# A change to a kernel

A Trainium2 kernel in raw Bass. Each change is traced through the code before it is run; then its result is given, and at the end why.

## The inputs

From the reference program:

~~~python
D_MODEL = 2048
BATCH = 1
SEQ = 256
DEPTH = 1
MIX_WIDTH = D_MODEL
RWKV_WIDTH = MIX_WIDTH // 2
CONV_WIDTH = MIX_WIDTH - RWKV_WIDTH
HEAD_DIM = 64
RWKV_HEADS = RWKV_WIDTH // HEAD_DIM
CONV_GROUPS = CONV_WIDTH // HEAD_DIM
CONV_K = 3
DECAY_LORA = max(32, int(round(1.8 * RWKV_WIDTH ** 0.5 / 32)) * 32)
AAA_LORA = max(32, int(round(1.8 * RWKV_WIDTH ** 0.5 / 32)) * 32)
GATE_LORA = max(32, int(round(0.6 * RWKV_WIDTH ** 0.8 / 32)) * 32)
RWKV_COLS = 3 * RWKV_WIDTH + DECAY_LORA + AAA_LORA + GATE_LORA
CONV_COLS = 3 * CONV_WIDTH
IN_COLS = RWKV_COLS + CONV_COLS
NORM_EPS = 1e-6
GN_EPS = 64e-5
PEER_HEADS = 8
N_KEYS = 128
N_EXPERTS = N_KEYS * N_KEYS
PEER_QUERY_DIM = 256
PEER_HALF = PEER_QUERY_DIM // 2
PEER_TOPK = 16
PEER_TOKEN_BLOCK = 128
kernel_name = 'hybrid_rwkv7_shortconv_peer_layer'
_drawn_inputs = setup_inputs
def setup_inputs(seed: int = 0) -> dict:
    key = jax.random.key(seed)
    ks = jax.random.split(key, 32)
    L, D = DEPTH, D_MODEL
    nrm = lambda k, shape, std: jax.random.normal(k, shape, jnp.float32) * std
    return {
        'x': nrm(ks[0], (BATCH, SEQ, D), 1.0),
        'c': nrm(ks[1], (BATCH, D), 1.0),
        'ada_w': nrm(ks[2], (L, D, 6 * D), 0.5 * D ** -0.5),
        'ada_b': nrm(ks[3], (L, 6 * D), 0.01),
        'pre_mix_w': 1.0 + nrm(ks[4], (L, D), 0.02),
        'post_mix_w': 1.0 + nrm(ks[5], (L, D), 0.02),
        'w_in': nrm(ks[6], (L, D, IN_COLS), D ** -0.5),
        'rwkv_mix': jax.random.uniform(ks[7], (L, RWKV_COLS), jnp.float32),
        'w0': -1.0 + nrm(ks[8], (L, RWKV_WIDTH), 0.5),
        'w_up': nrm(ks[9], (L, DECAY_LORA, RWKV_WIDTH), 0.1),
        'a0': nrm(ks[10], (L, RWKV_WIDTH), 0.1),
        'a_up': nrm(ks[11], (L, AAA_LORA, RWKV_WIDTH), 0.5 * AAA_LORA ** -0.5),
        'g_up': nrm(ks[12], (L, GATE_LORA, RWKV_WIDTH), GATE_LORA ** -0.5),
        'k_k': 0.85 + nrm(ks[13], (L, RWKV_WIDTH), 0.05),
        'k_a': 1.0 + nrm(ks[14], (L, RWKV_WIDTH), 0.05),
        'r_k': nrm(ks[15], (L, RWKV_HEADS, HEAD_DIM), 0.1),
        'ln_x_w': 1.0 + nrm(ks[16], (L, RWKV_WIDTH), 0.02),
        'ln_x_b': nrm(ks[17], (L, RWKV_WIDTH), 0.01),
        'conv_w': nrm(ks[18], (L, CONV_K, CONV_WIDTH), CONV_K ** -0.5),
        'conv_norm_w': 1.0 + nrm(ks[19], (L, CONV_WIDTH), 0.02),
        'w_out': nrm(ks[20], (L, MIX_WIDTH, D), MIX_WIDTH ** -0.5),
        'pre_ffn_w': 1.0 + nrm(ks[21], (L, D), 0.02),
        'post_ffn_w': 1.0 + nrm(ks[22], (L, D), 0.02),
        'w_q': nrm(ks[23], (L, D, PEER_HEADS * PEER_QUERY_DIM), D ** -0.5),
        'sub_keys_1': nrm(ks[24], (L, PEER_HEADS, N_KEYS, PEER_HALF), PEER_HALF ** -0.5),
        'sub_keys_2': nrm(ks[25], (L, PEER_HEADS, N_KEYS, PEER_HALF), PEER_HALF ** -0.5),
        'expert_u': nrm(ks[26], (L, N_EXPERTS, D), D ** -0.5),
        'expert_v': nrm(ks[27], (L, N_EXPERTS, D), (PEER_HEADS * PEER_TOPK) ** -0.5),
    }
def setup_inputs(seed=0):
    import zlib
    import numpy as np
    out = dict(_drawn_inputs(seed))
    spreads = {}
    factors = {'k_k': 2.943, 'ln_x_w': 3.373, 'ln_x_b': 5.758, 'post_ffn_w': 8.0}
    for name, (base, spread) in spreads.items():
        noise = np.random.default_rng([zlib.crc32(name.encode()), seed]).standard_normal(out[name].shape)
        drawn = base * np.exp(spread * noise) if base else spread * noise
        out[name] = __import__('jax').numpy.asarray(drawn.astype(out[name].dtype))
    for name, factor in factors.items():
        out[name] = (out[name] * factor).astype(out[name].dtype)
    return out
~~~

## The kernel

This version passes the check below. Parts that the changes do not touch are left out, as marked.

~~~python
from contextlib import ExitStack
import math
import numpy as np
import concourse.bass as bass
from concourse import mybir
ALU = mybir.AluOpType
ACT = mybir.ActivationFunctionType
AX = mybir.AxisListType
F32 = mybir.dt.float32
I32 = mybir.dt.int32
U32 = mybir.dt.uint32
BF16 = mybir.dt.bfloat16
P = 128
D = 2048
T = 256
TB = T // P
KC = D // P
# ... lines 18 to 21 left out
GROUP = 512
# ... lines 23 to 25 left out
R, K, V, B, C, X_ = range(6)
# ... lines 27 to 35 left out
HEADS, TOPK, NKEYS = 8, 16, 128
KTOP = HEADS * TOPK
# ... lines 38 to 51 left out
class Steps:
    def __init__(self, sem, names, lead=False):
        self.sem, self.names, self.per = sem, names.split(), len(names.split())
        assert len(set(self.names)) == self.per
        self.lead = self.per if lead else 0
        self.next = 0
    def at(self, name, i=0):
        return i * self.per + (self.lead + self.names.index(name) + 1)
    def done(self, ins, name):
        assert self.names[self.next % self.per] == name, (self.names[self.next % self.per], name)
# ... lines 62 to 68 stand in the diff
        ps = ctx.enter_context(nc.psum_tensor("ps", [P, 4096], F32))
        top = [0]
        def take(n):
            a = top[0]
            top[0] += n
            assert top[0] <= arena_size, top[0]
            return a
        def view(a, *shape):
            n = int(np.prod(shape))
            v = arena[:, a:a + n]
            if len(shape) == 2:
                v = v.rearrange("p (a b) -> p a b", a=shape[0])
            if len(shape) == 3:
                v = v.rearrange("p (a b c) -> p a b c", a=shape[0], b=shape[1])
            return v
        def new(*shape):
            return view(take(int(np.prod(shape))), *shape)
        def sem(name):
            return ctx.enter_context(nc.semaphore(name))
        def bank(b, lo=0, hi=512):
            return ps[:, b * 512 + lo:b * 512 + hi]
# ... lines 90 to 96 left out
        ident, ones = new(P), new(P)
        front_at = take(0)
# ... lines 99 to 101 left out
        cst = new(4)
# ... lines 103 to 105 left out
        gcol = new(2, KC)
        ss, lns, rstd = new(16), new(16), new(16)
        modt = new(KC)
        ring_at = take(0)
# ... lines 110 to 162 left out
        dense_at = arena_size - NKEYS * T
        half_at = [dense_at, dense_at + NKEYS * P]
        dense = view(dense_at, TB, NKEYS, P)
        top[0] = ring_at
        tile_at = [take(KU * P), take(KU * P)]
        top[0] = max(top[0], ring_at + SL)
# ... lines 169 to 171 left out
        repl = new(D // 4)
        cand = new(2, TOPK * TOPK)
        hot = [view(repl_at, 4, P), view(repl_at + 4 * P, 4, P)]
        eq = new(2 * TOPK, TOPK)
        topv, pos, hi_u, lo_u, hi_f, lo_f = (new(2, TOPK) for _ in range(6))
        iota, minus_p = new(P), new(1)
        iota16 = iota[:, 0:TOPK]
        gsum, grec = new(HEADS), new(HEADS)
        idx = new(TB, KTOP)
        idx2T = new(T)
        ident_h = new(P // 2).bitcast(BF16)
        idx1_h = [new(KTOP // 2).bitcast(BF16) for _ in range(TB)]
        actv, wv = new(TB, KTOP), new(TB, KTOP)
        assert take(0) <= ring_at + 3 * SL
        row_at = take(0)
        u_row = [new(GU) for _ in range(UROWS)]
        tile_at += [take(KU * P), take(KU * P)]
# ... lines 189 to 204 stand in the diff
        x_in, cols_in, keys_in, lw_in = sem("x_in"), sem("cols_in"), sem("keys_in"), sem("lora_up_in")
        consts = sem("constants_ready")
        z_out = sem("z_evacuated")
        stored = sem("out_stored")
# ... lines 209 to 232 left out
        a2 = Steps(sem("act_output"), "gw1 ln exp sqx0 ln0 exp0 sqx1 ln1 exp1 " + ACT_H + " rows")
        v2 = Steps(sem("vec_output"), "s2a s2 ga1 sq0 sq1 mx0 mx1 m5 ga2 xn0 xn1 " + VEC_H)
        p2 = Steps(sem("pe_output"), "gate1 " + " ".join(f"tr{k}" for k in range(0, KC, 2)) + " rows")
# ... lines 236 to 245 left out
        u_land = [sem(f"u_row_landed{s}") for s in range(UROWS)]
        u_dot = sem("u_row_multiplied")
        tile_land = [sem(f"u_tile_landed{s}") for s in range(len(u_tile))]
        tile_ps, tile_out = sem("u_tile_product"), sem("u_tile_evacuated")
        idxT_ps, idxT_out = sem("second_keys_turned"), sem("second_keys_evacuated")
# ... lines 251 to 260 stand in the diff
        NADA = (VECS - 2) * KC
        def early_tile(q):
            n = q % ADA_SLOTS
            return (ring[:, WSLOTS + n, :], land[WSLOTS + n]) if n < 2 else (early[:, n - 2, :], early_land[n - 2])
        def early_free(eng, q):
            g, pos = divmod(q, EPOS)
# ... lines 267 to 272 stand in the diff
        def _(sp):
            for q in range(2 * KC):
                if q >= ADA_SLOTS:
                    early_free(sp, q - ADA_SLOTS)
                dst, landed = early_tile(q)
                sp.dma_start(dst, ada[q]).then_inc(landed, 16)
                if q in (3, 11):
                    c = slice(q // 11 * SL // 2, (q // 11 + 1) * SL // 2)
                    for m in range(WSLOTS):
                        sp.dma_start(ring[:, m, c], w_in[m][:, c]).then_inc(land[m], 16)
            for q in range(2):
                early_free(sp, 2 * KC - 2 + q)
                sp.dma_start(ring[:, WSLOTS + q, :], ada[2 * KC + q]).then_inc(land[WSLOTS + q], 16)
            sp.wait_ge(p0.sem, p0.at("tr14"))
            sp.dma_start(lw.rearrange("p a b -> p (a b)"), lora_up[0]).then_inc(lw_in, 16)
            for t in range(3):
                m = WSLOTS + t
                sp.wait_ge(w_used, m - WSLOTS + 1)
                sp.dma_start(ring[:, m % WSLOTS, :], w_in[m]).then_inc(land[m % WSLOTS], 16)
            def round_loads(i, last):
                if not last:
                    sp.wait_ge(pn.sem, pn.at("g", i))
                    sp.dma_start(lw.rearrange("p a b -> p (a b)"), tile_of(lora_up, i + 1)).then_inc(lw_in, 16)
                for t in range(8):
                    if t < 6 and not last:
                        sp.wait_ge(w_used, i * 6 + (LORA + 6 + t - WSLOTS + 1))
                        s = (LORA + t) % WSLOTS
                        sp.dma_start(ring[:, s, :], tile_of(w_in, i * 6 + (LORA + 6 + t))).then_inc(land[s], 16)
                    if last and t < 6:
                        sp.wait_ge(w_used, LORA + 6 * PAIRS - WSLOTS + t + 1)
                        s = (LORA + t) % WSLOTS
                        sp.dma_start(ring[:, s, :], w_tail[t]).then_inc(land[s], 16)
                    if t < 6 or not last:
                        sp.wait_ge(ada_used, i * 8 + (2 + t - 1))
                        s = WSLOTS + t % 2
                        sp.dma_start(ring[:, s, :], tile_of(ada, i * 8 + (2 * KC + 2 + t))).then_inc(land[s], 16)
# ... lines 309 to 313 left out
            for e in (vm, am, pm, gm):
                sp.wait_ge(e.sem, PAIRS * e.per)
            sp.dma_start(xs[:, :, :], x.rearrange("(b p) n -> p b n", p=P)).then_inc(x_in, 16)
            sp.dma_start(kv.rearrange("p a b -> p (a b)"), keys).then_inc(keys_in, 16)
            for n in range(6, 22):
                m = LORA + 6 * PAIRS + n
                sp.wait_ge(w_used, m - WSLOTS + 1)
                sp.dma_start(ring[:, m % WSLOTS, :], w_tail[n]).then_inc(land[m % WSLOTS], 16)
            def query_tile(q):
                sp.dma_start(q_slot[q % len(q_slot)], w_tail[22 + q]).then_inc(q_land[q % len(q_slot)], 16)
            def product_tile(j):
                sp.dma_start(u_tile[j % len(u_tile)].rearrange("p a b -> p (a b)"), u_dense[j]).then_inc(tile_land[j % len(u_tile)], 16)
            sp.wait_ge(w_used, WOUT + 16)
            sp.wait_ge(ada_used, NADA)
            sp.wait_ge(m_out, 8)
            for q in range(4):
                query_tile(q)
            rows_of = lambda a: a.rearrange("(b p) n -> p b n", p=P)
            sp.wait_ge(v2.sem, v2.at("mx1"))
            sp.dma_start(rows_of(out), xs[:, :, :]).then_inc(stored, 16)
            for q in range(4, 10):
                sp.wait_ge(w_used, WOUT + 16 + 6 + q - 3)
                query_tile(q)
                if 5 <= q < 9:
                    product_tile(q - 5)
# ... lines 339 to 351 stand in the diff
        def _(pool):
            nconst = [0]
            def const(ins):
# ... lines 355 to 358 left out
            for t in (ident, lmask[:, :, :], m0T, bones):
# ... lines 360 to 364 left out
            for v, n in ((1e-6, 0), (64e-5, 1), (1e-12, 2), (0.0, 3)):
                const(nc.gpsimd.memset(cst[:, n:n + 1], v))
# ... lines 367 to 371 left out
            const(nc.gpsimd.affine_select(out=ident, in_=ident, compare_op=ALU.not_equal, fill=1.0, base=0,
# ... lines 373 to 446 left out
            with pool.Fori(0, 3) as it:
                for half in range(2):
                    pool_round(it * 2 + half, False)
            pool_round(6, False)
            pool_round(7, True)
            def gather(row, table, b, k, landed):
                nc.gpsimd.indirect_dma_start(
                    out=row, out_offset=None, in_=table[:, :],
                    in_offset=bass.IndirectOffsetOnAxis(ap=i32(idx[:, b, k:k + 1]), axis=0)).then_inc(landed, 16)
            pool.wait_ge(w_used, WOUT + 16 + 2)
# ... lines 457 to 462 stand in the diff
                    pool.wait_ge(picked, n // (2 * TOPK) + 1)
# ... lines 464 to 484 stand in the diff
        def _(act):
            act.dma_start(colp, cols).then_inc(cols_in, 16)
            act.dma_start(xn[:, :, :], x.rearrange("(b p) n -> p b n", p=P)).then_inc(x_in, 16)
            act.wait_ge(cols_in, 16)
            a0.done(nc.scalar.activation(tmp16, colp[:, C_C:C_C + KC], ACT.Exp, scale=-1.0), "expc")
            act.wait_ge(x_in, 16)
            for b in range(TB):
                a0.done(nc.scalar.activation(ring_junk(b), xn[:, b, :], ACT.Square, accum_out=ss[:, b:b + 1]), f"sq{b}")
            act.wait_ge(consts, NCONST)
            act.wait_ge(a0.sem, a0.at("sq1"))
            a0.done(nc.scalar.activation(lns[:, 0:2], ss[:, 0:2], ACT.Ln, bias=cst[:, 0:1], scale=1.0 / D), "ln")
            act.wait_ge(a0.sem, a0.at("ln"))
            a0.done(nc.scalar.activation(rstd[:, 0:2], lns[:, 0:2], ACT.Exp, scale=-0.5), "exp")
            for k in range(0, KC, 2):
                act.wait_ge(p0.sem, p0.at(f"tr{k}"))
                a0.done(nc.scalar.activation(hT[:, k:k + 2, :], bank3((k // 2) % 4, 2), ACT.Copy), f"e{k}")
            for k in range(KC):
                act.wait_ge(v0.sem, v0.at(f"n{k // EK}"))
                act.wait_ge(a0.sem, a0.at(f"e{k - k % 2}"))
                a0.done(nc.scalar.activation(hT[:, k, :], hT[:, k, :], ACT.Identity,
                                             bias=modc[:, 1, k:k + 1], scale=s1c[:, k:k + 1]), f"h{k}")
            def z_copy(m, dst):
                act.wait_ge(w_used, m + 1)
                nc.scalar.activation(dst, bank(6 + z_bank[0] % 2, 0, T), ACT.Copy).then_inc(z_out, 1)
                z_bank[0] += 1
            def z_copy_first(m, dst):
                act.wait_ge(w_used, m + 1)
                nc.scalar.activation(dst, bank(m, 0, T), ACT.Copy).then_inc(z_out, 1)
# ... lines 513 to 613 left out
            for g in range(4):
                act.wait_ge(w_used, WOUT + 4 * (g + 1))
                for b in range(TB):
                    if g or b:
                        act.wait_ge(m_sq, 2 * g + b)
                    nc.scalar.activation(junk[:, 0:GROUP], bank(OUT_BANKS[g][b]), ACT.Square, accum_out=ss[:, b * 4 + g:b * 4 + g + 1]).then_inc(m_sq, 1)
# ... lines 620 to 633 left out
            for k in ACT_K:
                act.wait_ge(p2.sem, p2.at(f"tr{k - k % 2}"))
                a2.done(nc.scalar.activation(h2T[:, k, :], bank(k // 2, k % 2 * T, k % 2 * T + T), ACT.Identity,
                                             bias=modc[:, 3, k:k + 1], scale=s2c[:, k:k + 1]), f"h{k}")
            for g in range(4):
                act.wait_ge(w_used, WOUT + 16 + 4 * (g + 1))
                for h in range(2):
                    nc.scalar.activation(qT[:, 4 * g + 2 * h:4 * g + 2 * h + 2, :], bank3(2 * (g % 2) + h, 2), ACT.Copy).then_inc(q_out, 1)
                if g == 0:
                    act.wait_ge(p2.sem, p2.at("rows"))
                    a2.done(nc.scalar.activation(junk[:, 0:GU], ps[:, 2048:2048 + GU], ACT.Copy), "rows")
                if g == 0:
                    act.wait_ge(stored, 16)
                for b in range(TB):
                    act.wait_ge(sc_ps, 2 * g + b + 1)
                    nc.scalar.activation(scores[b][:, 4 * g:4 * g + 4, :], bank3(4 + 2 * (g % 2) + b, 4), ACT.Copy).then_inc(sc_out, 1)
            for j in range(NKEYS):
                act.wait_ge(tile_ps, j + 1)
                if j == (junk_at - half_at[1]) // P:
                    act.wait_ge(u_dot, EARLY)
                if j == NKEYS - D // P:
                    act.wait_ge(picked, 8)
                nc.scalar.activation(dense[:, :, j, :], bank(5 + j % 2, 0, T).rearrange("p (b t) -> p b t", b=TB), ACT.Copy).then_inc(tile_out, 1)
            act.wait_ge(idxT_ps, 1)
            nc.scalar.activation(idx2T, bank(7, 0, T), ACT.Copy).then_inc(idxT_out, 1)
            for c in range(2 * 4):
                b, g = divmod(c, 4)
                act.wait_ge(gates, c + 1)
                gv = gate[:, b, g * 2 * TOPK:(g + 1) * 2 * TOPK]
                nc.scalar.activation(gv, gv, ACT.Exp).then_inc(ar, 1)
# ... lines 664 to 711 stand in the diff
            def columns(v, out_bank, at):
                for k in range(KC):
                    last = mm(bank(out_bank, at + k, at + k + 1), v[:, k * P:(k + 1) * P], ones[:, 0:1], start=True, stop=True)
                return last
            pe.wait_ge(consts, NCONST)
            def direct(g):
# ... lines 718 to 724 left out
                for v in range(2):
                    for c in range(EK):
                        last = mm(bank(6 + g % 2, v * EK + c, v * EK + c + 1), tile[:, v * EW + c * P:v * EW + (c + 1) * P], silu_c[:, 0:1],
# ... lines 728 to 812 left out
            def pe_round(i, par, last_round):
# ... lines 814 to 836 left out
                def turned(b, t, name):
# ... lines 838 to 964 left out
            def rows(col, banks):
                for k in range(KC):
                    last = mm(bank(banks[k // 4], k % 4 * P, k % 4 * P + P), col[:, k:k + 1].broadcast_to([P, P]), ident, start=True, stop=True)
                return last
# ... lines 969 to 991 left out
            def score(g):
                pe.wait_ge(q_out, 2 * (g + 1))
                if g == 0:
                    pe.wait_ge(keys_in, 16)
                    pe.wait_ge(a2.sem, a2.at("rows"))
# ... lines 997 to 1006 left out
            for g in range(4):
# ... lines 1008 to 1010 left out
                if g == 0:
                    p2.done(h_rows(0, 2048), "rows")
# ... lines 1013 to 1015 left out
            h_rows(1, GU).then_inc(h_ps, 1)
            pe.wait_ge(sc_out, 2 * 4)
            for j in range(NKEYS):
                pe.wait_ge(tile_land[j % len(u_tile)], 16 * (j // len(u_tile) + 1))
                if j >= 2:
                    pe.wait_ge(tile_out, j - 1)
                for k in range(KU):
                    last = mm(bank(5 + j % 2, 0, T), u_tile[j % len(u_tile)][:, k, :], h2T[:, k, :], start=(k == 0), stop=(k == KU - 1))
                last.then_inc(tile_ps, 1)
            pe.wait_ge(picked, 2 * 4)
            for b in range(TB):
# ... lines 1027 to 1037 stand in the diff
                    pe.wait_ge(tile_out, NKEYS)
                else:
                    pe.wait_ge(picked_out, 4 * (q - 1))
                pe.wait_ge(hot_out, 2 * q + 2)
                for i in range(4):
# ... lines 1043 to 1083 stand in the diff
            tt, ts, stt = V.tensor_tensor, V.tensor_scalar, V.scalar_tensor_tensor
            dve.wait_ge(a0.sem, a0.at("expc"))
            v0.done(ts(tmp16, tmp16, 1.0, None, ALU.add), "den")
            dve.wait_ge(v0.sem, v0.at("den"))
            v0.done(V.reciprocal(tmp16, tmp16), "rec")
# ... lines 1089 to 1091 left out
            def ada_tile(dst, slot, k):
                if k == 0:
                    ins = ts(dst, ring[:, slot, :], silu_c[:, 0:1], None, ALU.mult)
                else:
                    ins = stt(dst, ring[:, slot, :], silu_c[:, k:k + 1], dst, ALU.mult, ALU.add)
                ins.then_inc(ada_used, 1)
            def early_sums(g, lo, hi):
                for pos in range(lo, hi):
# ... lines 1100 to 1132 left out
            for n in range(LORA):
                dve.wait_ge(z_out, n + 1)
                if n == 0:
                    V.memset(zl[:, :, 0:1], 0.0).then_inc(zl_zero, 1)
# ... lines 1137 to 1149 left out
            def next_a(j, par, first=False):
# ... lines 1151 to 1158 left out
                for n, (name, src, d, mx, o) in enumerate((("zr", "dr", dr, MIX_R, zr), ("zk", "dk", dk, MIX_K, zk), ("zv", "dv", dv, MIX_V, zv))):
                    dve.wait_ge(gn.sem, gn.at(src, j))
# ... lines 1161 to 1189 left out
            def reduce_half(h, i):
                dve.wait_ge(mod_sum, i + h)
                V.tensor_reduce(modt[:, h * KC // 2:(h + 1) * KC // 2], ps[:, 1024:2048].rearrange("p (a b) -> p a b", b=P),
                                AX.X, ALU.add).then_inc(mod_red, 1)
            def vec_round(i, par, last):
# ... lines 1195 to 1257 left out
                if par and not last:
                    reduce_half(1, i)
                    dve.wait_ge(mod_red, i + 3)
                    V.tensor_copy(mod_row(i), modt).then_inc(mod_out, 1)
# ... lines 1262 to 1286 left out
            dve.wait_ge(x_in, 32)
# ... lines 1288 to 1318 left out
            def route(b, g, between=lambda: None):
# ... lines 1320 to 1339 left out
                tt(gb, topv[:, :, :], topv[:, :, 0:1].broadcast_to([P, 2, TOPK]), ALU.subtract).then_inc(gates, 1)
# ... lines 1341 to 1354 left out
                stt(i32(idx[:, b, own]), idx1f[:, b, own], float(NKEYS), idx2f[:, b, own], ALU.mult, ALU.add).then_inc(picked, 1)
# ... lines 1356 to 1364 left out
            def dots(lo, hi):
                for n in range(lo, hi):
                    b, k = divmod(n, KTOP)
                    if n == EARLY:
                        dve.wait_ge(h_ps, 1)
                    row = u_row[n % UROWS]
                    dve.wait_ge(u_land[n % UROWS], 16 * (n // UROWS + 1))
                    h = junk[:, 0:GU] if n < EARLY else ps[:, b * GU:(b + 1) * GU]
                    stt(row, row, 1.0, h, ALU.mult, ALU.mult, accum_out=actv[:, b, k:k + 1]).then_inc(u_dot, 1)
            def pick(q):
                dve.wait_ge(y_ps, q + 1)
                for i in range(4):
                    t = 4 * q + i
                    keyed = bank(5 + q % 2, i * P, (i + 1) * P)
                    stt(keyed, iota, idx2T[:, t:t + 1], keyed, ALU.is_equal, ALU.mult, accum_out=val1T[:, t:t + 1]).then_inc(picked_out, 1)
            dve.wait_ge(w_used, WOUT + 16 + 2)
            r(V.tensor_copy(ident_h, ident))
            dve.wait_ge(numbers, 2)
            route(0, 0)
            dve.wait_ge(a2.sem, a2.at("rows"))
            ndot, calls = [0], [0]
            def some_dots():
                calls[0] += 1
                if calls[0] % 14 % 4 != 3:
                    dots(ndot[0], ndot[0] + 2)
                    ndot[0] += 2
            for c in range(1, 8):
# ... lines 1392 to 1463 stand in the diff
FILL_AT = dict(atr=2, ktr=4, Xt0=5, T1_1=6, X1=7, Xt1=9, T1_2=10, X2=11, Xt2=13, T1_3=14, X3=15, Xt3=17, T1_4=18, X4=19, Xt4=21, T1_5=22, X5=24,
               qp=26, f=28, s2=30, s3=32, y=34, wa=38, end=48)
OUT_AT = dict(atr=0, ktr=0, Xt0=0, T1_1=1, X1=2, Xt1=2, T1_2=3, X2=4, Xt2=4, T1_3=5, X3=6, Xt3=6, T1_4=7, X4=8, Xt4=8, T1_5=9, X5=10,
              qp=10, f=11, s2=12, s3=12, y=12, wa=13, end=14)
TILES_AT = {"T1_1": 0, "T1_2": 1, "T1_3": 1, "T1_4": 2, "T1_5": 2, "qp": 3, "f": 3, "y": 4, "wa": 4, "end": 6}
KU = 7
# ... lines 1470 to 1483 stand in the diff
    import concourse.bacc as bacc
    from concourse.bass_utils import run_bass_kernel_spmd as run
    f = lambda a: np.asarray(a)
    as_cols = lambda v: v.reshape(-1, P).T
# ... lines 1488 to 1490 left out
    ab = f(ada_b)[0].reshape(VECS, D)
# ... lines 1492 to 1494 left out
    per = [mix[0:RW], mix[RW:2 * RW], mix[2 * RW:3 * RW], f(w0)[0], f(a0)[0], f(k_k)[0], f(k_a)[0], f(r_k)[0].reshape(-1),
           f(ln_x_w)[0], f(ln_x_b)[0], f(conv_w)[0, 0], f(conv_w)[0, 1], f(conv_w)[0, 2], f(conv_norm_w)[0],
           np.zeros(RW, np.float32), np.zeros(RW, np.float32)]
    pp = np.stack([as_cols(v) for v in per], 2).reshape(P, PAIRS * PC)
    cols = np.concatenate([as_cols(f(pre_mix_w)[0]), as_cols(f(pre_ffn_w)[0]), as_cols(f(post_mix_w)[0]), as_cols(f(post_ffn_w)[0]),
                           *(as_cols(ab[v]) for v in VEC_ORDER), as_cols(f(c)[0]), as_cols(lmix), np.zeros((P, 1), np.float32), pp], 1)
    ada = f(ada_w)[0].reshape(KC, P, VECS, D).transpose(2, 0, 1, 3)[list(VEC_ORDER)]
    ada = np.concatenate([ada[:2].reshape(2, EPOS, 2, P, EG, EW).transpose(4, 1, 3, 2, 0, 5).reshape(2 * KC, P, D),
                          ada[2:].reshape((VECS - 2) * KC, P, D)])
    def tiles(w, width, order=tuple(range(KC))):
        n = w.shape[1] // width
        return w.reshape(KC, P, n, width)[list(order)].reshape(TILES, KT, P, n, width).transpose(3, 0, 2, 1, 4).reshape(n * TILES, P, KT * width)
    lw = np.zeros((D, 384), np.float32)
    lw[:, :288] = wi[:, lora0:lora0 + 288]
    six = np.concatenate([wi[:, :lora0], wi[:, lora0 + 288:]], 1).reshape(D, 6, PAIRS, P).transpose(0, 2, 1, 3).reshape(D, 6 * PAIRS * P)
    w_main = np.concatenate([lw, six], 1).reshape(KC, P, WOUT, P).transpose(2, 1, 0, 3).reshape(WOUT, P, KC * P)
    up = np.zeros((4, P, RW), np.float32)
    up[0, 0:64] = f(w_up)[0]
    up[1, 64:P] = f(a_up)[0]
    up[2] = f(g_up)[0, 0:P]
# ... lines 1515 to 1527 stand in the diff
    for name, a in arrays.items():
        ins["in_" + name] = np.ascontiguousarray(a)
        aps.append(nc.dram_tensor("in_" + name, a.shape, F32, kind="ExternalInput").ap())
    out = nc.dram_tensor("out_0", (T, D), F32, kind="ExternalOutput").ap()
    build_layer(nc, *aps, out)
    r = run(nc, [ins], core_ids=[0])
    return r.results[0]["out_0"].reshape(1, T, D)
~~~

## The check

Each version is built for the chip and then run in the instruction-level simulator with its race detector on. The run must end, and the outputs must be finite and agree with the reference within bounds. A version can fail by a data race, a semaphore race, a deadlock, NaN or inf, wrong values, a read of memory that it has not written, or a refusal by the build. The simulator fills memory that was never written with NaN and refuses most reads of bytes that still belong to an earlier tile.

## Change 1, to the kernel above

~~~diff
--- before.py
+++ after.py
@@ -62,7 +62,7 @@
         self.next += 1
         return ins.then_inc(self.sem, 1)
 def build_layer(nc, x, cols, ada, w_in, w_tail, lora_up, keys,
-                u_dense, u_rows, expert_v, out):
+                u_dense, u_rows, v_dense, v_rows, out):
     with ExitStack() as ctx:
         arena_size = 53200
         arena = ctx.enter_context(nc.sbuf_tensor("arena", [P, arena_size], F32))
@@ -189,16 +189,15 @@
         assert take(0) <= dense_at, (take(0), dense_at)
         u_tile = [view(a, KU, P) for a in tile_at]
         gate, idx1f, idx2f = (view(front_at + n * TB * KTOP, TB, KTOP) for n in range(3))
-        val1T = view(front_at + 3 * TB * KTOP, T)
-        diag = [view(front_at + 3 * TB * KTOP + T + n * P, P) for n in range(2)]
+        val1T, wT = (view(front_at + (3 + n) * TB * KTOP, T) for n in range(2))
         q_slot = [ring[:, 7, :], view(yT_at, D), view(yT_at + D, D), gw1]
-        total = [view(half_at[0] + b * D, D) for b in range(TB)]
-        v_at = [0, D, ring_at] + [row_at + n * D for n in range(4)] + [half_at[0] + (TB + n) * D for n in range(6)]
-        V_EARLY, V_TILE = 7, 3
-        assert row_at + 4 * D <= dense_at and v_at[-1] + D <= half_at[1] and 2 * D <= TB * D
-        v_row = [view(a, D) for a in v_at]
-        xf = view(half_at[1], TB, D)
-        gw2, ff = view(half_at[1] + TB * D, D), view(half_at[1] + (TB + 1) * D, D)
+        total = [view(b * GU, GU) for b in range(TB)]
+        v_row = [view(TB * GU, GU)] + [u_row[(n + TB * KTOP - UROWS) % UROWS] for n in range(UROWS)]
+        pick_w = [eq.rearrange("p (a b) c -> p a (b c)", a=4), view((TB + 1) * GU, 4, P)]
+        assert (TB + 1) * GU + 4 * P <= KC * T
+        gw2, xf = view(half_at[0], D), view(half_at[0] + D, TB, D)
+        ff = [view(half_at[0] + (TB + 1) * D, D), view(half_at[1], D)]
+        squares = view(half_at[1] + D, D)
         land = [sem(f"slot_landed{s}") for s in range(RING)]
         early_land = [sem(f"early_landed{s}") for s in range(ADA_SLOTS - 2)]
         w_used, ada_used = sem("weight_tile_used"), sem("ada_tile_used")
@@ -251,10 +250,14 @@
         spread, hot_out = sem("first_keys_spread"), sem("one_hot_ready")
         y_ps, picked_out = sem("key_rows_ready"), sem("products_picked")
         valT_ps = sem("picked_products_turned")
+        turned, turn_out = sem("one_hot_turned"), sem("turned_one_hot_evacuated")
+        wT_ps, wT_out = sem("weights_turned"), sem("turned_weights_evacuated")
+        pool_w, vec_w = sem("weighted_one_hot_by_pool"), sem("weighted_one_hot_by_vec")
+        token_ps, token_out = sem("token_weights_ready"), sem("token_weights_evacuated")
         v_land = [sem(f"v_row_landed{s}") for s in range(len(v_row))]
-        v_sum, d_sum = sem("v_row_summed"), sem("v_row_summed_by_pe")
-        diag_out, merged = sem("diagonal_ready"), sem("pe_sums_merged")
+        v_sum = sem("v_row_summed")
         gw2_ps, gw2_out = sem("gate2_rows"), sem("gate2_rows_evacuated")
+        gated = sem("sums_gated")
         fin_v, fin_a, gelu_done, wv_done = sem("vec_final"), sem("act_final"), sem("gelu_done"), sem("weights_ready")
         act_done = sem("activations_ready")
         block = ctx.enter_context(nc.Block())
@@ -267,6 +270,8 @@
             if pos == 0:
                 eng.wait_ge(p0.sem, p0.at(f"w{g}"))
             eng.wait_ge(v0.sem, v0.at(f"d{g}_{pos}_1_1"))
+        def sums(b):
+            return ps[:, b * 5 * GROUP:b * 5 * GROUP + KU * P]
         def tile_of(a, n):
             return a[n] if isinstance(n, int) else a[bass.ds(n, 1)].rearrange("a p n -> p (a n)")
         @block.sync
@@ -339,13 +344,15 @@
             for j in range(4, NKEYS):
                 sp.wait_ge(tile_ps, j - 3)
                 product_tile(j)
-            sp.wait_ge(y_ps, T // 4)
-            sp.wait_ge(stored, 16)
-            sp.dma_start(xf[:, :, :], rows_of(out)).then_inc(x_in, 16)
+            for j in range(NKEYS, 2 * NKEYS):
+                sp.wait_ge(tile_ps, j - 3)
+                sp.dma_start(u_tile[j % len(u_tile)].rearrange("p a b -> p (a b)"), v_dense[j - NKEYS]).then_inc(tile_land[j % len(u_tile)], 16)
+                if j - 4 == NKEYS + (TB + 1) * D // P:
+                    sp.wait_ge(stored, 16)
+                    sp.dma_start(xf[:, :, :], rows_of(out)).then_inc(x_in, 16)
             for tb in range(TB):
-                for h in range(2):
-                    c = slice(h * D // 2, (h + 1) * D // 2)
-                    sp.wait_ge(fin_v, 4 * tb + 2 * (h + 1))
+                for h, c in enumerate(OUT_COLS):
+                    sp.wait_ge(fin_v, 2 * tb + h + 1)
                     sp.dma_start(out[tb * P:(tb + 1) * P, c], xf[:, tb, c]).then_inc(stored, 16)
             sp.wait_ge(stored, 16 * (2 * TB + 1))
         @block.gpsimd
@@ -457,6 +464,15 @@
             nc.gpsimd.iota(iota, [[1, P]], base=0, channel_multiplier=0, allow_small_or_imprecise_dtypes=True).then_inc(numbers, 1)
             nc.gpsimd.iota(minus_p, [[1, 1]], base=0, channel_multiplier=-1, allow_small_or_imprecise_dtypes=True).then_inc(numbers, 1)
             pool.wait_ge(w_used, WOUT + 16 + 5)
+            def weigh(q):
+                if q == 0:
+                    pool.wait_ge(wT_out, 1)
+                if q >= 2:
+                    pool.wait_ge(token_ps, q - 1)
+                for i in range(4):
+                    t = 4 * q + i
+                    nc.gpsimd.tensor_scalar(pick_w[q % 2][:, i, :], iota, idx2T[:, t:t + 1], wT[:, t:t + 1],
+                                            ALU.is_equal, ALU.mult).then_inc(pool_w, 1)
             for n in range(TB * KTOP):
                 b, k = divmod(n, KTOP)
                 if k % (2 * TOPK) == 0:
@@ -464,21 +480,19 @@
                 if n >= UROWS:
                     pool.wait_ge(u_dot, n - UROWS + 1)
                 gather(u_row[n % UROWS], u_rows, b, k, u_land[n % UROWS])
+                if n >= WEIGH_AT:
+                    weigh(n - WEIGH_AT)
             for n in range(TB * KTOP):
                 b, k = divmod(n, KTOP)
                 if n == 0:
                     pool.wait_ge(tile_ps, NKEYS)
-                if n == V_TILE:
-                    pool.wait_ge(u_dot, TB * KTOP)
-                if n == V_EARLY:
-                    pool.wait_ge(y_ps, P // 4)
-                if n >= len(v_row):
-                    before = n - len(v_row)
-                    if on_pe(before):
-                        pool.wait_ge(d_sum, pe_rows(before) + 1)
-                    else:
-                        pool.wait_ge(v_sum, before - pe_rows(before) + 1)
-                gather(v_row[n % len(v_row)], expert_v, b, k, v_land[n % len(v_row)])
+                elif n < len(v_row):
+                    pool.wait_ge(u_dot, TB * KTOP - UROWS + n)
+                else:
+                    pool.wait_ge(v_sum, n - len(v_row) + 1)
+                gather(v_row[n % len(v_row)], v_rows, b, k, v_land[n % len(v_row)])
+                if TB * KTOP - WEIGH_AT + n < P // 4:
+                    weigh(TB * KTOP - WEIGH_AT + n)
         def ring_junk(b):
             return yT.rearrange("p a b -> p (a b)")[:, b * D:(b + 1) * D]
         @block.scalar
@@ -664,48 +678,61 @@
             def one_hot(q):
                 act.wait_ge(spread, q + 1)
                 if q >= 2:
-                    act.wait_ge(y_ps, q - 1)
+                    act.wait_ge(turned, q - 1)
                 h = hot[q % 2].rearrange("p a b -> p (a b)")
-                nc.scalar.activation(h, bank(q % 2), ACT.Abs, bias=minus_p).then_inc(hot_out, 1)
+                nc.scalar.activation(h, bank(0), ACT.Abs, bias=minus_p).then_inc(hot_out, 1)
                 act.wait_ge(hot_out, 2 * q + 1)
                 nc.scalar.activation(h, h, ACT.Relu, bias=ones[:, 0:1], scale=-1.0).then_inc(hot_out, 1)
-            def diagonal(b, m):
-                d = b * PE_ROWS[0] + m
-                if d >= 2:
-                    act.wait_ge(d_sum, d - 1)
-                k = 3 * m + 2
-                nc.scalar.activation(diag[d % 2], ident, ACT.Copy, scale=wv[:, b, k:k + 1]).then_inc(diag_out, 1)
+            def by_token(q):
+                b, t = divmod(4 * q, P)
+                return dense[:, b, :, t:t + 4]
+            def keep_turned(q):
+                act.wait_ge(turned, q + 1)
+                nc.scalar.activation(by_token(q), bank(7).rearrange("p (t k) -> p k t", t=4), ACT.Copy).then_inc(turn_out, 1)
+            def keep_weights(q):
+                act.wait_ge(token_ps, q + 1)
+                nc.scalar.activation(by_token(q), bank(token_bank(q)).rearrange("p (t k) -> p k t", t=4), ACT.Copy).then_inc(token_out, 1)
             def gelu(b):
                 act.wait_ge(act_done, b + 1)
                 nc.scalar.activation(wv[:, b, :], actv[:, b, :], ACT.Gelu).then_inc(gelu_done, 1)
-            def norm(b, ready, count):
-                act.wait_ge(ready, count)
-                if b:
-                    act.wait_ge(fin_v, 4 * b)
-                nc.scalar.activation(ff, total[b], ACT.Square, accum_out=ss[:, 12 + b:13 + b]).then_inc(fin_a, 1)
-                act.wait_ge(fin_a, 3 * b + 1)
-                nc.scalar.activation(lns[:, 12 + b:13 + b], ss[:, 12 + b:13 + b], ACT.Ln, bias=cst[:, 0:1], scale=1.0 / D).then_inc(fin_a, 1)
-                act.wait_ge(fin_a, 3 * b + 2)
+            def square(src, col, w):
+                nc.scalar.activation(squares[:, 0:w], src, ACT.Square, accum_out=ss[:, col:col + 1]).then_inc(fin_a, 1)
+            def norm(b, n):
+                act.wait_ge(fin_a, n)
+                nc.scalar.activation(ss[:, 14 + b:15 + b], ss[:, 8 + b:9 + b], ACT.Identity, bias=ss[:, 12 + b:13 + b]).then_inc(fin_a, 1)
+                act.wait_ge(fin_a, n + 1)
+                nc.scalar.activation(lns[:, 12 + b:13 + b], ss[:, 14 + b:15 + b], ACT.Ln, bias=cst[:, 0:1], scale=1.0 / D).then_inc(fin_a, 1)
+                act.wait_ge(fin_a, n + 2)
                 nc.scalar.activation(rstd[:, 12 + b:13 + b], lns[:, 12 + b:13 + b], ACT.Exp, scale=-0.5).then_inc(fin_a, 1)
-            for q in range(P // 4 + 1):
+            for q in range(T // 4):
+                if q == P // 4 + 3:
+                    gelu(0)
                 one_hot(q)
-            gelu(0)
-            act.wait_ge(wv_done, 1)
-            for m in range(PE_ROWS[0]):
-                if P // 4 + 1 + m < T // 4:
-                    one_hot(P // 4 + 1 + m)
-                if m == P // 4 + 4:
-                    gelu(1)
-                diagonal(0, m)
-            act.wait_ge(wv_done, 2)
-            for m in range(PE_ROWS[1]):
-                if m == 4:
-                    norm(0, merged, 2)
-                    act.wait_ge(gw2_ps, 1)
-                    nc.scalar.activation(gw2[:, 0:3 * GROUP], ps[:, 2 * GROUP:5 * GROUP], ACT.Copy).then_inc(gw2_out, 1)
-                    nc.scalar.activation(gw2[:, 3 * GROUP:], bank(7), ACT.Copy).then_inc(gw2_out, 1)
-                diagonal(1, m)
-            norm(1, v_sum, TB * KTOP - sum(PE_ROWS))
+                if q:
+                    keep_turned(q - 1)
+                if q > P // 4 + LAG:
+                    keep_weights(q - P // 4 - LAG - 1)
+            keep_turned(T // 4 - 1)
+            for q in range(P // 4 - LAG - 1, P // 4):
+                keep_weights(q)
+            gelu(1)
+            nc.scalar.preload_act_table_set("natural_log_exp_and_others")
+            for q in range(P // 4, T // 4):
+                keep_weights(q)
+            act.wait_ge(gw2_ps, 1)
+            nc.scalar.activation(gw2[:, 0:3 * GROUP], ps[:, 2 * GROUP:5 * GROUP], ACT.Copy).then_inc(gw2_out, 1)
+            nc.scalar.activation(gw2[:, 3 * GROUP:], bank(7), ACT.Copy).then_inc(gw2_out, 1)
+            act.wait_ge(tile_ps, 2 * NKEYS)
+            act.wait_ge(v_sum, KTOP)
+            square(sums(0), 8, KU * P)
+            act.wait_ge(fin_a, 1)
+            square(total[0], 12, GU)
+            norm(0, 2)
+            square(sums(1), 9, KU * P)
+            act.wait_ge(fin_a, 6)
+            act.wait_ge(v_sum, TB * KTOP)
+            square(total[1], 13, GU)
+            norm(1, 7)
         @block.tensor
         def _(pe):
             mm = nc.tensor.matmul
@@ -1027,11 +1054,11 @@
                 last = nc.tensor.transpose(bank(7, b * P, (b + 1) * P), idx2f[:, b, :], ident)
             last.then_inc(idxT_ps, 1)
             def spread_keys(q):
-                if q >= 2:
-                    pe.wait_ge(hot_out, 2 * q - 3)
+                if q >= 1:
+                    pe.wait_ge(hot_out, 2 * q - 1)
                 for i in range(4):
                     b, t = divmod(4 * q + i, P)
-                    last = mm(bank(q % 2, i * P, (i + 1) * P), ident_h[:, t:t + 1].broadcast_to([P, P]), idx1_h[b], start=True, stop=True)
+                    last = mm(bank(0, i * P, (i + 1) * P), ident_h[:, t:t + 1].broadcast_to([P, P]), idx1_h[b], start=True, stop=True)
                 last.then_inc(spread, 1)
             def key_rows(q):
                 if q < 2:
@@ -1043,41 +1070,60 @@
                     b, t = divmod(4 * q + i, P)
                     last = mm(bank(5 + q % 2, i * P, (i + 1) * P), hot[q % 2][:, i, :], dense[:, b, :, t], start=True, stop=True)
                 last.then_inc(y_ps, 1)
-            def turn_products(b, to):
+            def turn_one_hot(q):
+                pe.wait_ge(turn_out, q) if q else pe.wait_ge(idxT_out, 1)
+                for i in range(4):
+                    last = nc.tensor.transpose(bank(7, i * P, (i + 1) * P), hot[q % 2][:, i, :], ident)
+                last.then_inc(turned, 1)
+            def turn_products(b):
                 pe.wait_ge(picked_out, (b + 1) * P)
-                nc.tensor.transpose(bank(to, 0, P), val1T[:, b * P:(b + 1) * P], ident).then_inc(valT_ps, 1)
-            def diagonal_row(b, m):
-                n = b * KTOP + 3 * m + 2
-                pe.wait_ge(diag_out, b * PE_ROWS[0] + m + 1)
-                pe.wait_ge(v_land[n % len(v_row)], 16 * (n // len(v_row) + 1))
-                for c in range(4):
-                    last = mm(bank(SUM_BANKS[b][c]), diag[(b * PE_ROWS[0] + m) % 2], v_row[n % len(v_row)][:, c * GROUP:(c + 1) * GROUP],
-                              start=(m == 0), stop=(m == PE_ROWS[b] - 1))
-                last.then_inc(d_sum, 1)
+                nc.tensor.transpose(bank(1 - b, 2 * P, 3 * P), val1T[:, b * P:(b + 1) * P], ident).then_inc(valT_ps, 1)
+            def turn_weights(b):
+                pe.wait_ge(wv_done, b + 1)
+                nc.tensor.transpose(bank(1 - b, 3 * P, 4 * P), wv[:, b, :], ident).then_inc(wT_ps, 1)
+            def token_weights(q):
+                if q < P // 4:
+                    pe.wait_ge(pool_w, 4 * (q + 1))
+                    pe.wait_ge(token_out, q) if q else None
+                    pe.wait_ge(turn_out, q + 1)
+                else:
+                    pe.wait_ge(vec_w, 4 * (q - P // 4 + 1))
+                    pe.wait_ge(token_out, q - 1)
+                    pe.wait_ge(turn_out, q + 1)
+                for i in range(4):
+                    b, t = divmod(4 * q + i, P)
+                    last = mm(bank(token_bank(q), i * P, (i + 1) * P), dense[:, b, :, t], pick_w[q % 2][:, i, :], start=True, stop=True)
+                last.then_inc(token_ps, 1)
             pe.wait_ge(u_dot, KTOP)
             spread_keys(0)
-            for q in range(P // 4):
-                spread_keys(q + 1)
-                key_rows(q)
-            pe.wait_ge(idxT_out, 1)
-            turn_products(0, 7)
-            for q in range(P // 4, T // 4):
+            for q in range(T // 4):
                 if q + 1 < T // 4:
                     spread_keys(q + 1)
                 key_rows(q)
+                turn_one_hot(q)
                 if q == P // 4:
-                    pe.wait_ge(u_dot, TB * KTOP)
-                    pe.wait_ge(act_done, 1)
-                diagonal_row(0, q - P // 4)
-            turn_products(1, 0)
-            for m in range(P // 4, PE_ROWS[0]):
-                diagonal_row(0, m)
-            pe.wait_ge(act_done, 2)
-            for m in range(PE_ROWS[1]):
-                diagonal_row(1, m)
-                if m == 1:
-                    pe.wait_ge(merged, 2)
-                    rows(gcol[:, 1, :], SUM_BANKS[0]).then_inc(gw2_ps, 1)
+                    turn_products(0)
+                if q == P // 4 + 3:
+                    turn_weights(0)
+                if q >= P // 4 + LAG:
+                    token_weights(q - P // 4 - LAG)
+            turn_products(1)
+            for q in range(P // 4 - LAG, P // 4):
+                token_weights(q)
+            turn_weights(1)
+            for q in range(P // 4, T // 4):
+                token_weights(q)
+            pe.wait_ge(token_out, T // 4)
+            for j in range(NKEYS):
+                s = (NKEYS + j) % len(u_tile)
+                pe.wait_ge(tile_land[s], 16 * ((NKEYS + j) // len(u_tile) + 1))
+                w = u_tile[s].rearrange("p a b -> p (a b)")
+                for b in range(TB):
+                    for lo, hi in ((0, GROUP), (GROUP, KU * P)):
+                        last = mm(sums(b)[:, lo:hi], dense[:, b, j, :], w[:, lo:hi], start=(j == 0), stop=(j == NKEYS - 1))
+                last.then_inc(tile_ps, 1)
+                if j == D // P - 1:
+                    rows(gcol[:, 1, :], (2, 3, 4, 7)).then_inc(gw2_ps, 1)
         @block.vector
         def _(dve):
             V = nc.vector
@@ -1392,72 +1438,83 @@
                 route(c // 4, c % 4, some_dots)
             dots(ndot[0], LATE)
             ndot[0] = LATE
-            def activations(b, at):
+            def activations(b):
+                dve.wait_ge(u_dot, (b + 1) * KTOP)
                 dve.wait_ge(valT_ps, b + 1)
-                tt(actv[:, b, :], bank(at, 0, P), actv[:, b, :], ALU.add).then_inc(act_done, 1)
+                tt(actv[:, b, :], bank(1 - b, 2 * P, 3 * P), actv[:, b, :], ALU.add).then_inc(act_done, 1)
             def weights(b):
                 dve.wait_ge(gelu_done, b + 1)
                 tt(wv[:, b, :], wv[:, b, :], gate[:, b, :], ALU.mult).then_inc(wv_done, 1)
-                dve.wait_ge(wv_done, b + 1)
+            def keep_weights(b):
+                dve.wait_ge(wT_ps, b + 1)
+                V.tensor_copy(wT[:, b * P:(b + 1) * P], bank(1 - b, 3 * P, 4 * P)).then_inc(wT_out, 1)
+            def weigh(q):
+                if q == P // 4:
+                    dve.wait_ge(wT_out, 2)
+                dve.wait_ge(token_ps, q - 1)
+                for i in range(4):
+                    t = 4 * q + i
+                    ts(pick_w[q % 2][:, i, :], iota, idx2T[:, t:t + 1], wT[:, t:t + 1], ALU.is_equal, ALU.mult).then_inc(vec_w, 1)
             nsum = [0]
-            def add_row(b, k):
-                n = b * KTOP + k
-                if on_pe(n):
-                    return
+            def add_row():
+                n = nsum[0]
+                b, k = divmod(n, KTOP)
                 dve.wait_ge(v_land[n % len(v_row)], 16 * (n // len(v_row) + 1))
                 row, w = v_row[n % len(v_row)], wv[:, b, k:k + 1]
                 if k == 0:
+                    dve.wait_ge(wv_done, b + 1)
                     ts(total[b], row, w, None, ALU.mult).then_inc(v_sum, 1)
                 else:
-                    dve.wait_ge(v_sum, nsum[0])
+                    dve.wait_ge(v_sum, n)
                     stt(total[b], row, w, total[b], ALU.mult, ALU.add).then_inc(v_sum, 1)
                 nsum[0] += 1
-            def merge(b):
-                dve.wait_ge(d_sum, sum(PE_ROWS[:b + 1]))
-                dve.wait_ge(v_sum, nsum[0])
-                at = 0
-                for lo, hi in ((2, 5), (7, 8)) if b == 0 else ((0, 2), (5, 7)):
-                    c = slice(at, at + (hi - lo) * GROUP)
-                    tt(total[b][:, c], ps[:, lo * GROUP:hi * GROUP], total[b][:, c], ALU.add).then_inc(merged, 1)
-                    at = c.stop
-                dve.wait_ge(merged, 2 * (b + 1))
+            def times_gate(b, half):
+                if half:
+                    dve.wait_ge(v_sum, (b + 1) * KTOP)
+                    tt(ff[b][:, KU * P:], total[b], gw2[:, KU * P:], ALU.mult).then_inc(gated, 1)
+                else:
+                    dve.wait_ge(tile_ps, 2 * NKEYS)
+                    dve.wait_ge(gw2_out, 2)
+                    tt(ff[b][:, 0:KU * P], sums(b), gw2[:, 0:KU * P], ALU.mult).then_inc(gated, 1)
             def finish(b):
-                dve.wait_ge(fin_a, 3 * b + 3)
-                dve.wait_ge(gw2_out, 2)
+                dve.wait_ge(fin_a, 5 * (b + 1))
+                dve.wait_ge(gated, 2 * (b + 1))
                 dve.wait_ge(x_in, 48)
-                for h in range(2):
-                    c = slice(h * D // 2, (h + 1) * D // 2)
-                    stt(ff[:, c], total[b][:, c], rstd[:, 12 + b:13 + b], gw2[:, c], ALU.mult, ALU.mult).then_inc(fin_v, 1)
-                    dve.wait_ge(fin_v, 4 * b + 2 * h + 1)
-                    tt(xf[:, b, c], xf[:, b, c], ff[:, c], ALU.add).then_inc(fin_v, 1)
+                for c in OUT_COLS:
+                    stt(xf[:, b, c], ff[b][:, c], rstd[:, 12 + b:13 + b], xf[:, b, c], ALU.mult, ALU.add).then_inc(fin_v, 1)
             dve.wait_ge(idxT_out, 1)
-            for q in range(P // 4):
+            for q in range(T // 4):
                 pick(q)
                 if q in (2, 4):
                     gate_sums(q // 2 - 1)
-                more = 2 if q % 8 in (1, 4, 6) else 1
-                dots(ndot[0], ndot[0] + more)
-                ndot[0] += more
-            activations(0, 7)
+                if q == P // 4:
+                    activations(0)
+                if q == P // 4 + 3:
+                    weights(0)
+                if q == P // 4 + 4:
+                    keep_weights(0)
+                if q >= P // 4 or q % 4:
+                    dots(ndot[0], min(ndot[0] + 1, TB * KTOP))
+                    ndot[0] = min(ndot[0] + 1, TB * KTOP)
             dots(ndot[0], TB * KTOP)
-            weights(0)
-            for m in range(P // 4):
-                pick(P // 4 + m)
-                for k in range(3 * m, 3 * m + 3):
-                    add_row(0, k)
-            for k in range(3 * P // 4, KTOP):
-                if k == 102:
-                    activations(1, 0)
-                if k == 110:
-                    weights(1)
-                add_row(0, k)
-            merge(0)
-            for k in range(KTOP):
-                if k == 12:
-                    finish(0)
-                if k == 3 * PE_ROWS[1] + 9:
-                    merge(1)
-                add_row(1, k)
+            activations(1)
+            add_row()
+            weights(1)
+            add_row()
+            keep_weights(1)
+            for q in range(P // 4, T // 4):
+                weigh(q)
+                if q % 3 == 2:
+                    add_row()
+            while nsum[0] < TB * KTOP - 8:
+                add_row()
+            times_gate(0, 0)
+            times_gate(0, 1)
+            times_gate(1, 0)
+            finish(0)
+            while nsum[0] < TB * KTOP:
+                add_row()
+            times_gate(1, 1)
             finish(1)
 NCONST = 40
 WOUT = LORA + 6 * PAIRS
@@ -1470,14 +1527,12 @@
 GU = D - KU * P
 UROWS = 6
 EARLY = 48
-LATE = TB * KTOP - 48
-PE_ROWS = (KTOP // 3, 33)
-SUM_BANKS = ((2, 3, 4, 7), (0, 1, 5, 6))
-def on_pe(n):
-    b, k = divmod(n, KTOP)
-    return k % 3 == 2 and k < 3 * PE_ROWS[b]
-def pe_rows(n):
-    return sum(on_pe(i) for i in range(n))
+LATE = TB * KTOP - 60
+LAG = 6
+WEIGH_AT = LATE + 36
+OUT_COLS = (slice(0, KU * P), slice(KU * P, D))
+def token_bank(q):
+    return 1 if q < P // 4 else 2 + q % 2
 def kernel(x, c, ada_w, ada_b, pre_mix_w, post_mix_w, w_in, rwkv_mix, w0, w_up, a0, a_up, g_up, k_k, k_a, r_k,
            ln_x_w, ln_x_b, conv_w, conv_norm_w, w_out, pre_ffn_w, post_ffn_w, w_q, sub_keys_1, sub_keys_2,
            expert_u, expert_v):
@@ -1515,13 +1570,14 @@
     up[3, 0:32] = f(g_up)[0, P:]
     lora_up = up.reshape(4, P, PAIRS, P).transpose(2, 1, 0, 3).reshape(PAIRS, P, 4 * P)
     keys = np.stack([f(sub_keys_1)[0], f(sub_keys_2)[0]], 1).reshape(KC, NKEYS, P).transpose(2, 0, 1).reshape(P, KC * NKEYS)
-    eu = f(expert_u)[0]
+    eu, ev = f(expert_u)[0], f(expert_v)[0]
     arrays = {
         "x": f(x)[0], "cols": cols, "ada": ada, "w_in": w_main,
         "w_tail": np.concatenate([tiles(f(w_out)[0], GROUP, OUT_K), tiles(f(w_q)[0], GROUP)]),
         "lora_up": lora_up, "keys": keys,
         "u_dense": eu[:, :KU * P].reshape(NKEYS, NKEYS, KU, P).transpose(1, 3, 2, 0).reshape(NKEYS, P, KU * NKEYS),
-        "u_rows": eu[:, KU * P:], "expert_v": f(expert_v)[0],
+        "u_rows": eu[:, KU * P:],
+        "v_dense": ev[:, :KU * P].reshape(NKEYS, NKEYS, KU * P).transpose(1, 0, 2), "v_rows": ev[:, KU * P:],
     }
     nc = bacc.Bacc("TRN2", target_bir_lowering=False, num_devices=1)
     ins, aps = {}, []
~~~

### Trace

1. Hunks in order.
- Arguments: `v_dense`, `v_rows` replace `expert_v`.
- Layout: `wT`, `total` at arena 0, seven `v_row`, `pick_w`, `gw2`/`xf`/`ff`/`squares` inside `dense`.
- Semaphores: `turned`, `turn_out`, `wT_ps`, `wT_out`, `pool_w`, `vec_w`, `token_ps`, `token_out`, `gated`. Helper `sums(b)`.
- SP: 128 more tiles into `u_tile`, `xf` reload, new output column split.
- Pool: `weigh` in both gather loops, new gather waits.
- ACT: one-hots from bank 0 only, bank 7 and token-bank evacuations, new norm.
- PE: `spread_keys` in bank 0, transposes, `token_weights`, dense value product.
- DVE: `weigh`, `times_gate`, fewer dots before `pick`.
- Host: `LATE` 196, `LAG` 6, `WEIGH_AT` 232, value tables.

2. Layout. GU = 2048 - 896 = 1152. `total` is 0..2304, `v_row[0]` 2304..3456, `pick_w[1]` 3456..3968, under the asserted 4096. The old code already placed value rows at 0 and D once `tile_ps` reached 128, and h2T feeds those products. `v_row[0]` waits `tile_ps` 128. `pick_w[1]` follows `wT_out`, which follows PE work later than the products. `pick_w[0]` is `eq`, 32*16 = 512 = 4*128 elements, free after routing. `wT` is front_at+1024..1280, where `diag` lay. Each new name has a writer before its first reader.

3. Are the shared u rows free? (256-6)%6 = 4, so `v_row[1]` is `u_row[4]`, last used by u gather 250. Value gather n=1 waits `u_dot` 251, which is dot 250. n=6 uses `u_row[3]`, last gather 255, and waits 256. n=7 reuses slot 0 and waits `v_sum` 1. Exact.

4. Value mapping. The transposed hot gives [k, key1], stored at `dense[:, b, :, t]`. `pick_w` is (iota == idx2)*w, [k, key2]. The product is [key1, key2], evacuated to `dense[key1, b, key2, t]`. `v_dense` transposed (1,0,2) is [key2, key1, 896], matching stationary `dense[:, b, j, :]`. The index idx1*128+idx2 agrees. Values hold.

5. Is `dense` overwritten too soon? `keep_turned(q)` waits `turned` q+1, issued after `key_rows(q)`; the Trainium skill's TensorE page says matmuls finish in program order, so those reads are over. `keep_weights(q)` waits `token_ps` q+1. `hot[q%2]` waits `turned` q-1, the transpose of q-2. Bank 0 is rewritten by spread q only after `hot_out` 2q-1, the Abs of q-1.

6. Pool against DVE dots. ndot is 196 at q=0, 220 before q=32, then 189+q after iteration q. Pool stops in `weigh(0)` after gather 232; DVE has needed only rows below 225 when it reaches `keep_weights(0)` at q=36. Before that: PE turns products at q=32, ACT gelu precedes `one_hot(35)`, DVE `weights(0)` follows `pick(35)`, and PE `turn_weights(0)` follows `key_rows(35)`. No cycle there.

7. A middle trip: `weigh(k)` follows gather 232+k, needing `u_dot` 227+k, reached in DVE iteration 38+k. `token_weights(k)` stands in PE iteration 38+k after `key_rows(38+k)`, so `pick(38+k)` can finish first. Its `token_out` k comes from ACT iteration 38+k, waiting on a token of the previous PE iteration. Closed.

8. The end: PE does token 25 at q=63, then 26..31. `weigh(24..31)` ride on value gathers 0..7. Gather 7 needs `v_sum` 1. Does `weights(1)` block it? It needs gelu(1), behind `keep_weights(31)`, hence `weigh(31)`, hence `v_sum` 1. DVE's first `add_row()` stands before `weights(1)` and uses only row 0 and `wv_done` 1. That line breaks the loop.

9. Second half. DVE `weigh(32)` waits `wT_out` 2 and `token_ps` 31, so token 30 has released slot 0; `weigh(33)` waits for token 31. Token 32 in bank 2 waits `token_out` 31, token 34 waits 33, meaning token 32 was evacuated. The last b=1 dot reads banks 2..4 before `vec_w` rises.

10. Shared banks. Bank 1 holds turned products and weights of b=0, each read by DVE before the next PE write through `wv_done` or `wT_out`/`pool_w`. Bank 0 does this for b=1 after `hot_out` 128. `sums(0)` is columns 0..896 (banks 0,1), `sums(1)` 2560..3456 (banks 5,6); pieces 512 and 384 stay in one bank. PE waits `token_out` 64 first, and picks were covered by `picked_out` 256. Gate rows use 2,3,4,7, disjoint.

11. Late buffers. `gw2` covers b=0 keys 0..15, written after j=15. SP at j=180 waits `tile_ps` 177, so keys through 48 are done; `xf` covers 16..47. `ff` and `squares` wait `tile_ps` 256. Tile slot (128+j)%4 waits the matching 16-multiple. `x_in` 48 is all three loads. `stored` ends at 80.

12. ACT norm: squares give `fin_a` 1,2; norm 3,4,5; b=1 gives 6,7 then 8,9,10. `finish` waits 5 and 10, and `gated` 2 and 4. Both table-set groups are coherent. `preload_act_table_set` is a builder call whose rules the printed lines do not give.

13. At the end ACT `square(sums(0))` and DVE `times_gate(0, 0)` both start from `tile_ps` 256 and read banks 0,1, with no mutual wait; likewise `sums(1)`. Neither writes the bank, so no data is misordered. The Trainium skill's PSUM page counts reads against reads by two engines as a collision on silicon. The stated check names bank conflicts among accesses that nothing orders; whether it counts two reads is not shown. This stays the open risk.

14. Forecast: waits, slots and mapping agree through the last trips. The riskiest write is reuse of `dense` for weights, closed by `act.wait_ge(token_ps, q + 1)`. The remaining doubt is the unordered pair of PSUM reads, then the table preload. A pass is more likely.

Verdict before the run: it passes the check (chance of passing: 75 in 100).

### Result

The version failed with a data race.

~~~text
PsumBankConflict: PSUM bank conflict (core 0): DVE READ(ps) and the earlier Activation READ(ps) both use PSUM bank 0, partitions 0-31, and nothing orders them: the earlier instruction is Activation instruction #805 and engine DVE is only synchronized with Activation instructions through #804.
Prior Instruction I-5163 : ACT Activation wait:S[v_row_summed]>=128 out=[dt.float32@arena_set+38864:[[53200, 128], [1, 896]], dt.float32@arena_set+6208:[[53200, 128], [1, 1]]] in=[dt.float32@ps_set:[[4096, 128], [1, 896]], 0, 1, 0] func=ActivationFunctionType.Square  update:S[act_final]++1
Current Instruction I-14108 : DVE TensorTensor wait:S[gate2_rows_evacuated]>=2 out=[dt.float32@arena_set+26576:[[53200, 128], [1, 896]]] in=[dt.float32@ps_set:[[4096, 128], [1, 896]], dt.float32@arena_set+20432:[[53200, 128], [1, 896]]] op=AluOpType.mult  update:S[sums_gated]++1
~~~

## Trying a fix

Step 13 found it: ACT #805, `square(sums(0), 8, KU * P)`, and DVE `times_gate(0, 0)` both read bank 0, while DVE is synchronized only through #804. `sums(1)` repeats the slip. Each gate product must wait for its own square: `fin_a` 1 and 6.

~~~diff
--- before.py
+++ after.py
@@ -1476,4 +1476,5 @@
                     dve.wait_ge(tile_ps, 2 * NKEYS)
                     dve.wait_ge(gw2_out, 2)
+                    dve.wait_ge(fin_a, 5 * b + 1)
                     tt(ff[b][:, 0:KU * P], sums(b), gw2[:, 0:KU * P], ALU.mult).then_inc(gated, 1)
             def finish(b):
~~~

The wait covers both pairs: banks 0 and 1 after `fin_a` 1, banks 5 and 6 after 6. ACT needs only `tile_ps` 256 and `v_sum` 128 to reach count 6, and DVE has issued 248 sums by then, so no cycle arises. `finish` keeps its counts 5 and 10. No other unordered pair shows in the printed tail, though the message may have hidden a fault in the final stores or norm. Chance of passing: 90 in 100.

The patched version passed the check.

The message reports only the pair on bank 0; the pair on `sums(1)` follows from the printed code. With `dve.wait_ge(fin_a, 5 * b + 1)` both pairs are ordered and the version passes; it was not run on a chip. It gives up the overlap: `times_gate(1, 0)` now follows `norm(0, 2)` too. "Each gate product must wait" is false: half 1 reads SBUF, and ACT could instead follow DVE.

## Why change 1 failed

The Trainium skill's PSUM page gives the rule that decides the case: two engines may not access one bank and quadrant at once, reads against reads included. Before the change these sums had one reader: `merge(b)` added them into `total[b]` on DVE, and `norm` squared `total[b]` in SBUF.

On a chip. A chip would be harmed where the reads overlap. The PSUM page reports that ScalarE-read with VectorE-read raised `PSUM_COLLISION` on 20 of 20 executes and mostly returned wrong data. This kernel on a chip: not run.

The trace in hindsight. Step 13 found the exact pair and recalled the rule, then left it open: "whether it counts two reads is not shown". It weighed "no data is misordered", a test for ordinary memory that is not enough for two engines on one PSUM bank and quadrant. It also says that the stated check names bank conflicts, which the printed check does not: it lists a data race, and the message reports the bank conflict as one. The rule that it recalled was enough to forecast a failure, because nothing orders ACT's square of `sums(b)` against `times_gate(b, 0)`: the wait on `gw2_out` covers only ACT instructions before the squares. Step 14 then turned a fault present in the printed order into a "remaining doubt".

Step 10 checked bank sharing against PE only and closed before the two readers of `sums(b)` were compared.

Step 6 is loose by one: before iteration 36's dot, 224 dots are issued, so rows below 224 were needed. Step 12's doubt about `preload_act_table_set` was no fault for this check: the patched version keeps that line and passes.

To carry over. When a change makes two engines access one PSUM bank on the same 32-partition quadrant, look for an order between the two accesses, by a direct wait or through other waits, whether they read or write. A common wait on the matmul orders neither reader of its result against the other.
